# A change to a kernel

A Trainium2 kernel in raw Bass. Each change is traced through the code before it is run; then its result is given, and at the end why.

## The inputs

From the reference program:

~~~python
D_MODEL = 2048
BATCH = 1
SEQ = 256
DEPTH = 1
CTX_LEN = 256
GRID_W = 64
ATTN_HEADS = 8
ATTN_HEAD_DIM = 64
ATTN_VALUE_DIM = 2 * ATTN_HEAD_DIM
ATTN_WIDTH = ATTN_HEADS * ATTN_VALUE_DIM
QK_WIDTH = 2 * ATTN_HEADS * ATTN_HEAD_DIM
ROPE_THETA = 10000.0
Q_BLOCK = 128
POOL_WINDOWS = (2, 4, 8, 16)
POOL_GROUPS = len(POOL_WINDOWS)
POOL_WIDTH = D_MODEL // 2
POOL_GROUP_DIM = POOL_WIDTH // POOL_GROUPS
N_BRANCHES = 2
D_FF = 4 * D_MODEL
EPS = 1e-6
Q_OFF = 0
K_OFF = Q_OFF + QK_WIDTH
V_OFF = K_OFF + QK_WIDTH
P_OFF = V_OFF + ATTN_WIDTH
G_OFF = P_OFF + POOL_WIDTH
IN_WIDTH = G_OFF + N_BRANCHES * D_MODEL
DEPTH_2 = 2
N_MIXERS = 3
HEAD_DIM = 64
ROPE_DIM = HEAD_DIM // 4
ROPE_THETA_2 = 500000.0
NORM_EPS = 1e-5
A_HEADS = D_MODEL // HEAD_DIM
A_KV_HEADS = A_HEADS // 8
A_GROUP = A_HEADS // A_KV_HEADS
A_WIDTH = A_HEADS * HEAD_DIM
A_KV_WIDTH = A_KV_HEADS * HEAD_DIM
A_IN = 2 * A_WIDTH + 2 * A_KV_WIDTH
A_WINDOW = 128
A_QBLOCK = 128
B_HEADS = D_MODEL // HEAD_DIM
def setup_inputs(seed=0):
    out = dict(first_inputs(seed))
    for name, value in second_inputs(seed + 1).items():
        if name != "x":
            out[name + "_2"] = value
    return out
def setup_inputs(seed=0):
    import zlib
    import numpy as np
    out = dict(_drawn_inputs(seed))
    spreads = {}
    factors = {'q_norm_w': 4.414,
     'k_norm_w': 3.638,
     'lambda_q1': 8.0,
     'lambda_q2': 3.935,
     'norm_w_2': 8.0,
     'final_norm_w_2': 2.784,
     'a_sinks_2': 8.0,
     'b_cmp_k_pos_2': 8.0,
     'b_cmp_k_w1_2': 3.632,
     'b_cmp_k_w2_2': 3.637,
     'b_cmp_v_pos_2': 6.603}
    for name, (base, spread) in spreads.items():
        noise = np.random.default_rng([zlib.crc32(name.encode()), seed]).standard_normal(out[name].shape)
        drawn = base * np.exp(spread * noise) if base else spread * noise
        out[name] = __import__('jax').numpy.asarray(drawn.astype(out[name].dtype))
    for name, factor in factors.items():
        out[name] = (out[name] * factor).astype(out[name].dtype)
    return out
~~~

## The kernel

This version passes the check below. Parts that the changes do not touch are left out, as marked.

~~~python
from contextlib import ExitStack
import concourse.bass as bass
import concourse.mybir as mybir
import numpy as np
F32, F32R, I32 = mybir.dt.float32, mybir.dt.float32r, mybir.dt.int32
ACT = mybir.ActivationFunctionType
ALU = mybir.AluOpType
AX = mybir.AxisListType
P = 128
D = 2048
KT = D // P
NW = 512
UK = 4
L = 256
T = L // P
# ... lines 16 to 19 left out
HD = 64
KVG = 4
HG = 8
NC = 15
NEG = -1.0e30
# ... lines 25 to 59 left out
for _u in range(UNITS):
    LOADS += ["plain"] + LOADED_BEHIND[_u]
LOAD_OF_UNIT = [n for n, kind in enumerate(LOADS) if kind == "plain"]
LOAD_OF_COND = [n for n, kind in enumerate(LOADS) if kind == "mod"]
LOAD_OF_SUM = [n for n, kind in enumerate(LOADS) if kind == "sum"]
# ... lines 65 to 83 left out
STEPS = {0: ("turn", "b_kc"), 2: ("hidden", 0), 4: ("turn_hidden", 0), 5: ("out", 0), 6: ("turn", "b_vc"),
         7: ("turn", "b_q0"), 8: ("hidden", 1), 9: ("turn", "b_q1"), 10: ("turn_hidden", 1), 11: ("out", 1),
         12: ("turn", "b_ks"), 13: ("norm", 1), 14: ("turn", "b_kw"), 15: ("turn", "b_q2")}
def plus(base, step, i):
    return base if i is None else base + step * i
def dit_kernel(nc, a, out):
    ctx = ExitStack()
    sb = lambda n, s, d=F32: ctx.enter_context(nc.sbuf_tensor(n, s, d))
    sem = lambda n: ctx.enter_context(nc.semaphore(n))
    v3 = lambda ap, n: ap.rearrange("p (t n) -> p t n", n=n)
    raw = sb("raw", [P, 4, UK, NW])
    whi = sb("whi", [P, 2, UK, NW], F32R)
    wlo = sb("wlo", [P, 2, UK, NW], F32R)
    xhi = sb("xhi", [P, KT, L], F32R)
    xlo = sb("xlo", [P, KT, L], F32R)
    with nc.sbuf_tensor("hhi", [P, 8, L], F32R) as hhi, nc.sbuf_tensor("hlo", [P, 8, L], F32R) as hlo:
        pass
    qkv = sb("qkv", [P, 10240])
    with nc.sbuf_tensor("front", [P, 8192], F32), nc.sbuf_tensor("ghi", [P, KT, L], F32R) as ghi, \
            nc.sbuf_tensor("glo", [P, KT, L], F32R) as glo:
        pass
    with nc.sbuf_tensor("front2", [P, 12288], F32), nc.sbuf_tensor("chi", [P, 4, L], F32R) as chi, \
            nc.sbuf_tensor("clo", [P, 4, L], F32R) as clo:
# ... lines 107 to 114 left out
    scale_x, shift_x = sb("scale_x", [P, KT]), sb("shift_x", [P, KT])
# ... lines 116 to 126 left out
    mtmp = v3(big[:, 1024:2048], NW)
# ... lines 128 to 133 left out
    scale_ctx, shift_ctx = big[:, 3648:3664], big[:, 3664:3680]
# ... lines 135 to 144 left out
    dT = v3(res[:, 2048:4096], L)
# ... lines 146 to 150 left out
    heads = v3(res[:, 0:2048], L)
# ... lines 152 to 185 left out
    ATTN["a"].update(
        qT=queries_of(qT_a), kT=(kT_a, kT_a), gate=qkv[:, 6144:7168], half=4 * [qkv[:, 7168:8192]], norm=qkv[:, 9216:9472],
# ... lines 188 to 192 left out
    ATTN["b"].update(
        qT=queries_of(qT_b), kT=(kTs, kTw), gate=qkv[:, 9216:10240], half=half_b, norm=tab[:, 384:640],
# ... lines 195 to 204 left out
    hT, hT_wide = v3(z2[:, 0, 768:888], 60), v3(z2[:, 1, 0:960], 480)
    gT = qkv[:, 9984:10240]
    FLAT_TO = {"a_k": kT_a, "b_kc": kcT, "b_vc": kcT, "b_ks": kTs, "b_kw": kTw}
    for g in range(KVG):
        FLAT_TO[f"a_q{g}"], FLAT_TO[f"b_q{g}"] = qT_a[:, 1024 * g:1024 * (g + 1)], qT_b[:, 1024 * g:1024 * (g + 1)]
    fin_w, fin_junk = qkv[:, 3072:5120], v3(qkv[:, 5120:9216], D)
    acc = ctx.enter_context(nc.psum_tensor("acc", [P, 4, NW], F32))
    turn = ctx.enter_context(nc.psum_tensor("turn", [P, 2, NW], F32))
# ... lines 213 to 219 stand in the diff
    turned = sem("turned")
    hi_rounded, xt_ready = sem("hi_rounded"), sem("xt_ready")
    act_chain, dve_chain = sem("act_chain"), sem("dve_chain")
    params_in, setup_turned, cols_ready = sem("params_in"), sem("setup_turned"), sem("cols_ready")
    silu_exp, modw_ready, strips_ready = sem("silu_exp"), sem("modw_ready"), sem("strips_ready")
    sumsq_ready, mean_ready, rstd_ready = sem("sumsq_ready"), sem("mean_ready"), sem("rstd_ready")
    normed = sem("normed")
    modcol_ready, modcol_taken = sem("modcol_ready"), sem("modcol_taken")
    modrow_ready, bias_in, c_in, rows_in = sem("modrow_ready"), sem("bias_in"), sem("c_in"), sem("rows_in")
    ctx_in, first_params_in, b_mod_in = sem("ctx_in"), sem("first_params_in"), sem("b_mod_in")
    cond_ready, lam_done, sin_arg, sin_done = sem("cond_ready"), sem("lam_done"), sem("sin_arg"), sem("sin_done")
    lam_sum, half_set = sem("lam_sum"), sem("half_set")
    pool_in, pooled, pooled_copied = sem("pool_in"), sem("pooled"), sem("pooled_copied")
    slab_ready, slab_turned, slabT_ready = sem("slab_ready"), sem("slab_turned"), sem("slabT_ready")
    scores1, max1, exp1, attn1 = sem("scores1"), sem("max1"), sem("exp1"), sem("attn1")
    attn_turned, attnT_ready, head_out, head_done = sem("attn_turned"), sem("attnT_ready"), sem("head_out"), sem("head_done")
    head_sq = sem("head_sq")
    cond_summed, norm_columns, norm_taken = sem("cond_summed"), sem("norm_columns"), sem("norm_taken")
    y_done, y_ready, head_turned, headT_ready, up_hi, up_ready = (sem(n) for n in (
        "y_done", "y_ready", "head_turned", "headT_ready", "up_hi", "up_ready"))
    first_rows_done, first_rows_added = sem("first_rows_done"), sem("first_rows_added")
    x_in = [sem(f"x_in{n}") for n in range(4)]
    squared, res_done, norm_ready = (sem(n) for n in ("squared", "res_done", "norm_ready"))
    ctx_cond_ready, x_scaled = sem("ctx_cond_ready"), sem("x_scaled")
    zeroed, q_roped, sinks_set = sem("zeroed"), sem("q_roped"), sem("sinks_set")
    gT_ready, gates_turned = sem("gT_ready"), sem("gates_turned")
    weighted, final_act, final_dve = sem("weighted"), sem("final_act"), sem("final_dve")
    masks_in, roped, dup_ready, norm_set = (sem(n) for n in ("masks_in", "roped", "dup_ready", "norm_set"))
    flat_turned, flat_copied, norm_turned, norm_copied = (sem(n) for n in (
        "flat_turned", "flat_copied", "norm_turned", "norm_copied"))
    scored, topped, sink_set, exped, weighed, summed, round_summed, taken, gate_tanh, o_ready, o_hi = (sem(n) for n in (
        "scored", "topped", "sink_set", "exped", "weighed", "summed", "round_summed", "taken", "gate_tanh", "o_ready", "o_hi"))
    probs_turned = sem("probs_turned0"), sem("probs_turned1")
    probsT_ready = sem("probsT_act"), sem("probsT_dve")
    cmp_scored, cmp_topped, cmp_exped, cmp_weighed, cmp_pT_ready, v_wide_ready = (sem(n) for n in (
        "cmp_scored", "cmp_topped", "cmp_exped", "cmp_weighed", "cmp_pT_ready", "v_wide_ready"))
    cmp_w_in, blk_ready, hid_ready = (sem(n) for n in ("cmp_w_in", "blk_ready", "hid_ready"))
    gelu_x, gelu_arg, gelu_tanh, gelu_done, hT_turned, hT_ready, cmp_out, cmp_stored = (sem(n) for n in (
        "gelu_x", "gelu_arg", "gelu_tanh", "gelu_done", "hT_turned", "hT_ready", "cmp_out", "cmp_stored"))
    gated, fin_in, out_sent = sem("gated"), sem("fin_in"), sem("out_sent")
# ... lines 260 to 264 left out
        (quarter, n) = divmod(p, 12)
# ... lines 266 to 271 left out
    def chained(eng, signal):
        count = [0, 0]
        def link(ins, i=None):
            count[0] += 1
            ins.then_inc(signal, 1)
            eng.wait_ge(signal, plus(count[0], count[1], i))
        def looped(per, turns):
            count[1] = per
            start = count[0]
            def end():
                assert count[0] - start == per, (count[0] - start, per)
                count[0], count[1] = start + per * turns, 0
# ... lines 284 to 287 left out
    def _(sp):
        count = {"load": 0, "plain": 0, "mod": 0, "sum": 0}
        def load(kind, src, narrow=False):
            n = count["load"]
            assert LOADS[n] == kind
            count["load"], count[kind] = n + 1, count[kind] + 1
            if n >= 4:
                before = LOADS[0:n - 3]
                if before[-1] == "plain":
                    sp.wait_ge(lo_ready, 2 * before.count("plain"))
                elif before[-1] == "mod":
# ... lines 299 to 304 stand in the diff
            k, b = count["mod"] % 4, count["mod"] // 4
            c0 = (0 if b % 2 else D) + b // 2 * NW
            load("mod", a["w_mod"][k * 512:(k + 1) * 512, c0:c0 + NW])
        def load_summed():
            k, b = count["sum"] % 4, count["sum"] // 4
            c0 = 3 * D + b * NW if b < 8 else (2 * D, 5 * D)[(b - 8) // 4] + b % 4 * NW
            load("sum", a["w_mod"][k * 512:(k + 1) * 512, c0:c0 + NW])
        def load_unit(src, narrow=False):
            u = count["plain"]
            load("plain", src, narrow)
            for kind in LOADED_BEHIND[u]:
                if kind == "mod":
# ... lines 317 to 326 left out
        for c in range(CONDITIONS_FIRST):
            load_condition()
            if c == 3:
                sp.dma_start(res3, a["x"].rearrange("(t p) n -> p t n", p=P)).then_inc(rows_in, 16)
        for quarter in range(4):
            for b, (name, j) in enumerate(FRONT):
                c0 = FRONT_COLS[name] + j * NW
                load_unit(a["w_in"][quarter * 512:(quarter + 1) * 512, c0:c0 + NW])
                if (quarter, b) == (0, 2):
                    sp.dma_start(rows3, a["ctx"].rearrange("(t p) n -> p t n", p=P)).then_inc(ctx_in, 16)
# ... lines 337 to 362 left out
        assert count["load"] == len(LOADS)
        for t, half, through, n in ((0, 0, final_act, 1), (0, 1, final_act, 2), (1, 0, final_dve, 1), (1, 1, final_act, 3)):
            cols = slice(half * W1, (half + 1) * W1)
            sp.wait_ge(through, n)
            sp.dma_start(out[t * P:(t + 1) * P, cols], rows3[:, t, cols]).then_inc(out_sent, 16)
        sp.wait_ge(out_sent, 64)
    @block.gpsimd
    def _(pool):
# ... lines 371 to 386 left out
        for dst, src in first:
            pool.dma_start(dst, src).then_inc(first_params_in, 16)
# ... lines 389 to 399 left out
        for dst, src in small:
            slow = {"allow_slow_non_contiguous": True} if dst.dtype == I32 else {}
            pool.dma_start(dst, src, **slow).then_inc(params_in, 16)
# ... lines 403 to 454 left out
            root(RMS["final"] + t, 1, first=t)
    @block.scalar
    def _(act):
        for signal in (head_sq, exp1):
            act.sem_inc(signal, 1)
        link, looped = chained(act, act_chain)
        def split_halves(first, n, i=None, per=0, loads=0):
            loads = loads or per
# ... lines 463 to 469 stand in the diff
                    on = slice(half * UK // 2, (half + 1) * UK // 2)
                    act.activation(whi[:, k % 2, on], raw[:, n % 4, on], ACT.Copy).then_inc(hi_ready, 1)
        def split(u, n, i=None, per=0, loads=0):
            split_halves(2 * u, 2 * n, i, per, loads)
        def group_done(last, i=None, per=0):
            act.wait_ge(units_used, plus(2 * last + 2, 2 * per, i))
        def banks(g):
            return acc[:, 2 * (g % 2):2 * (g % 2) + 2, :]
        def build(g, k, dst, scale=None, shift=None, i=None, per=0):
            bank = turn[:, g % 2, :]
            act.wait_ge(turned, plus(g + 1, per, i))
            out2 = dst[:, k:k + 2, :].rearrange("p k n -> p (k n)")
            if scale is None:
                act.activation(out2, bank, ACT.Copy).then_inc(hi_rounded, 1)
            elif shift is None:
                for n in range(2):
                    ins = act.activation(dst[:, k + n, :], bank[:, n * L:(n + 1) * L], ACT.Copy, scale=scale(k + n))
                ins.then_inc(hi_rounded, 1)
            else:
                if g % 8 >= 2:
                    act.wait_ge(xt_ready, g - 1)
                for n in range(2):
                    ins = act.activation(mtmp[:, g % 2, n * L:(n + 1) * L], bank[:, n * L:(n + 1) * L],
                                         ACT.Identity, scale=scale(k + n), bias=shift(k + n))
                link(ins)
                act.activation(out2, mtmp[:, g % 2, :], ACT.Copy).then_inc(hi_rounded, 1)
# ... lines 496 to 502 left out
        act.activation(cols1[:, 96:128], aux[:, 0, 0:32], ACT.Copy).then_inc(cols_ready, 1)
# ... lines 504 to 509 left out
        def copy_front_condition(m):
            act.wait_ge(cond_used, 4 * m + 4)
            act.wait_ge(modcol_ready, 1 + m)
            act.activation(modrow1, aux[:, 0, :], ACT.Copy).then_inc(modrow_ready, 1)
        def front_build(n):
            quarter, rows, pair = n // 4, n // 2 % 2, n % 2
            scale, shift = ((scale_x, shift_x), (scale_ctx, shift_ctx))[rows]
            dst = (xhi[:, 4 * quarter + 2 * pair:4 * quarter + 2 * pair + 2, :], chi[:, 2 * pair:2 * pair + 2, :])[rows]
            act.wait_ge(turned, n + 1)
            act.wait_ge((cond_ready, ctx_cond_ready)[rows], quarter + 1)
            if n >= 2:
                act.wait_ge(xt_ready, n - 1)
            if rows:
                act.wait_ge(units_used, 16 * quarter)
            for c in range(2):
                kt = 4 * quarter + 2 * pair + c
                ins = act.activation(mtmp[:, n % 2, c * L:(c + 1) * L], turn[:, n % 2, c * L:(c + 1) * L], ACT.Identity,
                                     scale=scale[:, kt:kt + 1], bias=shift[:, kt:kt + 1])
# ... lines 528 to 535 stand in the diff
        copy_front_condition(0)
        act.wait_ge(setup_turned, 2)
        act.activation(cols1[:, 0:96], turn[:, 0, 0:96], ACT.Copy)
        act.activation(big[:, 2304:2688], turn[:, 1, 0:384], ACT.Copy)
        act.activation(sinks[:, :], turn[:, 1, 384:416], ACT.Copy)
        act.activation(cols2[:, :], turn[:, 0, P:P + V_END], ACT.Copy).then_inc(cols_ready, 1)
        act.wait_ge(rows_in, 16)
        for i in range(T):
# ... lines 544 to 549 left out
        for quarter in range(4):
            for b in range(8):
# ... lines 552 to 583 left out
                if quarter == 3 and b in (3, 4):
                    for n in range(2 * (b - 3), 2 * (b - 3) + 2):
                        act.wait_ge(pooled, n + 1)
                        act.activation(dT[:, 2 * n:2 * n + 2, :].rearrange("p k n -> p (k n)"), turn[:, n % 2, :], ACT.Copy)\
                           .then_inc(pooled_copied, 1)
        u0, g0 = UNIT["att"], GROUP["att"]
        def copy_pool(g):
            act.wait_ge(y_done, g + 1)
            for d in range(2):
                ins = act.activation(dT[:, 2 * g + d, :], acc[:, 3, d * L:(d + 1) * L], ACT.Copy,
                                     scale=cols2[:, V_POOL + 2 * g + d:V_POOL + 2 * g + d + 1])
            ins.then_inc(y_ready, 1)
        def copy_head(h):
            act.wait_ge(head_turned, h + 1)
            act.activation(heads[:, h, :], aux[:, 1, 256:512], ACT.Copy, scale=cols2[:, V_SUBLN:V_SUBLN + 1]).then_inc(headT_ready, 1)
        def round_up(g):
            src = dT[:, 2 * g:2 * g + 2, :] if g < 4 else heads[:, 2 * g - 8:2 * g - 6, :]
# ... lines 601 to 605 left out
            act.activation(xhi[:, 2 * g:2 * g + 2, :], src, ACT.Copy).then_inc(up_hi, 1)
        for h in range(HEADS1):
            act.wait_ge(slab_turned, 1 + (h + 1))
            act.activation(slabT, aux_flat[:, 0:768], ACT.Copy).then_inc(slabT_ready, 1)
            def exponentials(t):
                act.wait_ge(max1, plus(t + 1, T, h))
                for c in range(2):
                    ins = act.activation(prob[:, c, :], turn[:, c, :], ACT.Exp, scale=HD ** -0.5,
                                         bias=lam[:, c:c + 1], accum_out=lam[:, 2 + c:3 + c])
                ins.then_inc(exp1, 1)
            def copy_probs(t):
                act.wait_ge(attn_turned, plus(t + 1, T, h))
                act.activation(probT, aux[:, 0, :], ACT.Copy).then_inc(attnT_ready, 1)
            def copy_output(t):
                act.wait_ge(head_out, plus(t + 1, T, h))
                act.activation(orow[:, t, :], acc[:, 2, 0:VD], ACT.Copy).then_inc(head_sq, 1)
# ... lines 622 to 638 left out
            act.activation(gates[:, :, h * NW:(h + 1) * NW], banks(0), ACT.Tanh, scale=0.5).then_inc(acc_freed, 1)
# ... lines 640 to 663 left out
        def build_rows(g, t, k, dst):
# ... lines 665 to 667 left out
            for n in range(4):
                on = slice(n * P, (n + 1) * P)
                ins = act.activation(mtmp[:, g % 2, on], turn[:, g % 2, on], ACT.Identity, scale=scale_x[:, k + n:k + n + 1],
                                     bias=shift_x[:, k + n:k + n + 1])
            link(ins)
            act.activation(dst[:, k:k + 4, t * P:(t + 1) * P], v3(mtmp[:, g % 2, :], P), ACT.Copy).then_inc(hi_rounded, 1)
# ... lines 674 to 683 left out
        build_rows(0, 0, 0, xhi)
        split_halves(u0 + 2, 1)
        squares(3, GROUP["wo"] + 3, rows3, (1,))
        build_rows(1, 0, 4, xhi)
        split_halves(u0 + 3, 1)
        build_rows(2, 1, 0, xhi)
        build_rows(3, 1, 4, xhi)
        for g in range(4, 8):
            build(BUILD["mlp"] + g, 2 * g, xhi, lambda k: scale_x[:, k:k + 1], lambda k: shift_x[:, k:k + 1])
            if g < 6:
                split_halves(u0 + g, 1)
        def quarter(e, u0, b0, loads=16):
# ... lines 696 to 710 left out
            for n in range(4):
                split(u0 + 10 + 2 * n, 1, e, 16, loads)
                if e is None and n:
                    for g in (2 * n - 2, 2 * n - 1):
                        build(BUILD["a"] + g, 2 * g, xhi, norm_a)
# ... lines 716 to 721 left out
        def scaled(dst, src, func, scale):
            for t in range(T):
                ins = act.activation(dst[:, t], src[:, t], func, scale=scale[:, t:t + 1])
# ... lines 725 to 732 left out
        def copy_turned(name):
            act.wait_ge(flat_turned, FLAT[name] + 1)
            act.activation(FLAT_TO[name], turn_flat, ACT.Copy).then_inc(flat_copied, 1)
        def copy_norm(n, at):
            act.wait_ge(norm_turned, n + 1)
            act.activation(at["norm"], aux[:, 1, 0:L], ACT.Copy).then_inc(norm_copied, 1)
        u0 = UNIT["a_in"]
        for g in range(5):
            if g == 0:
                split_halves(2 * u0 + 4, 3)
                for n in (6, 7):
                    build(BUILD["a"] + n, 2 * n, xhi, norm_a)
# ... lines 745 to 754 left out
            if g == 0:
                act.wait_ge(norm_ready, 1)
                scaled(kv_a, banks(0), ACT.Copy, norm).then_inc(acc_freed, 1)
            else:
                scaled(q2[:, :, (g - 1) * NW:g * NW], banks(g), ACT.Copy, norm_q).then_inc(acc_freed, 1)
        def attention(name):
# ... lines 761 to 764 left out
            def exponentials(q):
# ... lines 766 to 770 left out
                for c in range(2):
                    for u in range(2):
# ... lines 773 to 775 left out
                        ins = act.activation(x, x, ACT.Exp, scale=-1.0, bias=m8[:, q % 2, k:k + 1],
                                             accum_out=s8[:, q % 2, k:k + 1])
                ins.then_inc(exped, 1)
            def copy_probs(q):
# ... lines 780 to 783 left out
                act.activation(at["probT"][q % 2][:, 0:2 * keys], turn[:, 0, 0:2 * keys], ACT.Copy).then_inc(probsT_ready[0], 1)
            def gate_tanhs(g):
                act.wait_ge(acc_freed, GROUP[at["z"]] + g + 1)
                act.wait_ge(taken, r0 + 2 * g)
                act.activation(at["gate"], at["half"][g], ACT.Tanh).then_inc(gate_tanh, 1)
            def outputs(n):
                g, t = divmod(n, T)
                act.wait_ge(taken, r0 + n + 1)
                act.activation(ghi[:, 4 * g:4 * g + 4, t * P:(t + 1) * P], v3(at["o"][n], P), ACT.Copy).then_inc(o_hi, 1)
# ... lines 793 to 795 left out
            for q in range(ns + 3):
# ... lines 797 to 800 left out
                elif q == ns:
# ... lines 802 to 814 left out
        for i in range(3, 16):
            split(UNIT["a_out"] + i + 2, 1)
            for g in NEXT_ROWS.get(i, ()):
                build(BUILD["b"] + g, 2 * g, xhi, norm_b)
        u0, g0 = UNIT["b_att"], GROUP["b_att"]
        for n in range(4):
            if n == 0:
                split(u0 + 2, 1)
                for g in (6, 7):
                    build(BUILD["b"] + g, 2 * g, xhi, norm_b)
# ... lines 825 to 831 left out
            if n < 3:
                scaled(kv6[:, :, n * NW:(n + 1) * NW], banks(g0 + n), ACT.Copy, norm).then_inc(acc_freed, 1)
            else:
                act.activation(gT, banks(g0 + 3)[:, 0, 0:L], ACT.Copy).then_inc(gT_ready, 1)
        def step(kind, n):
            if kind == "turn":
                copy_turned(n)
            elif kind == "norm":
                copy_norm(n, ATTN["b"])
            elif kind == "hidden":
                act.wait_ge(hid_ready, n + 1)
                act.activation(hx, aux[HD:HD + 60, 0, 0:256], ACT.Copy).then_inc(gelu_x, 1)
                act.wait_ge(gelu_arg, n + 1)
                act.activation(hy, hy, ACT.Tanh, scale=0.7978845608028654).then_inc(gelu_tanh, 1)
            elif kind == "turn_hidden":
                act.wait_ge(hT_turned, n + 1)
                if n == 0:
                    act.activation(hT, v3(aux[:, 1, 0:120], 60), ACT.Copy).then_inc(hT_ready, 1)
                else:
                    for k in range(2):
                        src = aux[:, 1, k * 60:(k + 1) * 60].rearrange("p (g n) -> p g n", g=KVG)
                        ins = act.activation(hT_wide[:, k, :].rearrange("p (g h n) -> p g h n", g=KVG, h=HG),
                                             src.unsqueeze(2).to_broadcast([P, KVG, HG, NC]), ACT.Copy)
                    ins.then_inc(hT_ready, 1)
            elif kind == "out":
                act.wait_ge(cmp_out, n + 1)
                if n == 0:
                    for c in range(2):
                        on = slice(c * HD, (c + 1) * HD)
                        ins = act.activation(kc_pair[on, :, c, :], aux[on, 0, 0:60].rearrange("p (g n) -> p g n", g=KVG), ACT.Copy)
                    ins.then_inc(cmp_stored, 1)
                else:
                    act.activation(v_all, aux[0:HG * NC, 0, 0:256], ACT.Copy).then_inc(cmp_stored, 1)
        for u in range(16):
            split(u0 + 13 + u + 2, 1)
            if u == 0:
                act.wait_ge(gates_turned, 1)
                scaled(gate_b, v3(banks(g0 + 3)[:, 1, 0:L], P)[:, :, 0:B_GATES], ACT.Sigmoid, norm).then_inc(acc_freed, 1)
            if u in STEPS:
                step(*STEPS[u])
            if u % 4 == 3:
                group_done(u0 + 13 + u)
                scaled(q2[:, :, u // 4 * NW:(u // 4 + 1) * NW], banks(g0 + u // 4), ACT.Copy, norm_q).then_inc(acc_freed, 1)
# ... lines 875 to 879 left out
        for t in range(T):
# ... lines 881 to 883 left out
            for half in range(t, 2):
                part = rows3[:, t, half * W1:(half + 1) * W1]
                act.activation(part, part, ACT.Copy, scale=rstd[:, t:t + 1]).then_inc(final_act, 1)
    @block.vector
    def _(dve):
        dve.sem_inc(modcol_taken, 1)
        link, looped = chained(dve, dve_chain)
        bc = lambda ap, shape: ap.to_broadcast(shape)
        def split_halves(first, n, i=None, per=0):
            for k, half in ((h // 2, h % 2) for h in range(first, first + n)):
                if k < UNITS:
                    on = slice(half * UK // 2, (half + 1) * UK // 2)
                    dve.wait_ge(hi_ready, plus(2 * k + 1 + half, 2 * per, i))
                    dve.tensor_tensor(wlo[:, k % 2, on], raw[:, LOAD_OF_UNIT[k] % 4, on], whi[:, k % 2, on].bitcast(F32), ALU.subtract)\
# ... lines 898 to 904 left out
        def build(g, k, hi, lo, scale=None, shift=False, i=None, per=0):
            dve.wait_ge(hi_rounded, plus(g + 1, per, i))
            bank = turn[:, g % 2, :]
            flat = lambda x: x[:, k:k + 2, :].rearrange("p k n -> p (k n)")
            if shift:
                dve.tensor_tensor(flat(lo), mtmp[:, g % 2, :], flat(hi).bitcast(F32), ALU.subtract).then_inc(xt_ready, 1)
            elif scale is None:
                dve.tensor_tensor(flat(lo), bank, flat(hi).bitcast(F32), ALU.subtract).then_inc(xt_ready, 1)
            else:
                for n in range(2):
                    ins = dve.scalar_tensor_tensor(lo[:, k + n, :], bank[:, n * L:(n + 1) * L], scale(k + n),
                                                   hi[:, k + n, :].bitcast(F32), ALU.mult, ALU.subtract)
                ins.then_inc(xt_ready, 1)
        def left_operand_of_conditions():
            sc = silu_c[:, :, :].rearrange("p c k -> p k c")
            dve.memset(cflat[:, 2 * KT:], 0.0).then_inc(modw_ready, 1)
            dve.tensor_copy(cvec, sc).then_inc(modw_ready, 1)
# ... lines 922 to 927 left out
        dve.wait_ge(c_in, 48)
        dve.tensor_copy(strips.rearrange("p (n k) -> p n k", k=4), ident[:, :].rearrange("p (k n) -> p n k", k=4))\
           .then_inc(strips_ready, 1)
        def first_mean(t0):
            dve.wait_ge(sumsq_ready, t0 + T)
            dve.tensor_scalar(mean[:, t0:t0 + T], lam[:, 4 + t0:4 + t0 + T], 1.0 / D, EPS1, ALU.mult, ALU.add).then_inc(mean_ready, 1)
        def first_norm(t0):
            dve.wait_ge(rstd_ready, t0 // T + 1)
# ... lines 936 to 968 stand in the diff
            dve.wait_ge(hi_rounded, n + 1)
            flat = lambda x: x[:, to:to + 2, :].rearrange("p k n -> p (k n)")
            dve.tensor_tensor(flat(lo), mtmp[:, n % 2, :], flat(hi).bitcast(F32), ALU.subtract).then_inc(xt_ready, 1)
        def add_product(p):
            front_done(dve, p)
            dve.wait_ge(acc_freed, p - 11)
            dst = front_destination(p)
            dve.tensor_tensor(dst, banks(p), dst, ALU.add).then_inc(acc_freed, 1)
        def tables():
            dve.wait_ge(params_in, 16 * SMALL)
            for n in range(2):
                ins = dve.tensor_tensor_reduce(out=big[:, 3680:3744], in0=lamv[:, 2 * n, :], in1=lamv[:, 2 * n + 1, :], scale=1.0,
# ... lines 981 to 1005 left out
        def mean_squares(h, i):
            src = qk6[:, :, bass.ds(h * P, P)]
            link(dve.tensor_tensor(slab, src, src, ALU.mult), i)
            link(dve.tensor_reduce(mean[:, 0:12], slab.rearrange("p s (c d) -> p (s c) d", c=2), AX.X, ALU.add), i)
            dve.tensor_scalar(mean[:, 0:12], mean[:, 0:12], 1.0 / HD, EPS1, ALU.mult, ALU.add).then_inc(mean_ready, 1)
        def rotate(h, i, root):
            src = qk6[:, :, bass.ds(h * P, P)]
            dve.wait_ge(rstd_ready, root)
            link(dve.tensor_tensor(pairs_of(slab), pairs_of(src),
# ... lines 1015 to 1024 left out
        def sum_rows(total, c, k, tiles, i=None):
            n = LOAD_OF_SUM[c]
            if tiles[0] == 0:
                dve.wait_ge(raw_in[n % 4], plus(16 * (n // 4 + 1), 80, i))
            for kk in tiles:
                kt = UK * k + kk
                x = cflat[:, 2 * kt:2 * kt + 1]
                if kt == 0:
                    ins = dve.tensor_scalar(total, raw[:, n % 4, kk], x, None, ALU.mult)
                else:
                    ins = dve.scalar_tensor_tensor(total, raw[:, n % 4, kk], x, total, ALU.mult, ALU.add)
                if kk < UK - 1:
                    link(ins, i)
            if tiles[-1] == UK - 1:
                ins.then_inc(cond_summed, 1)
                dve.wait_ge(cond_summed, plus(c + 1, 4, i))
        norm_summed = 0
        def sum_for_norm(count):
            for c in range(norm_summed, norm_summed + count):
                if c >= 8 and c % 4 == 0:
                    dve.wait_ge(norm_columns, c // 4 - 1)
# ... lines 1046 to 1059 stand in the diff
                products = [12 * quarter + p for p, (c, _) in enumerate(FRONT_PRODUCTS[quarter]) if c == b]
                sums = FRONT_SUMS[quarter][b]
                if quarter < 3 and b == COLUMNS_AT + 1:
                    take_front_condition(2 * (quarter + 1))
                if (quarter, b) == (0, 2):
                    first_mean(T)
                    first_norm(T)
                norm_summed = sum_for_norm(min(sums, 1))
# ... lines 1068 to 1100 left out
        def low_up(g):
            dve.wait_ge(up_hi, g + 1)
            src = dT[:, 2 * g:2 * g + 2, :] if g < 4 else heads[:, 2 * g - 8:2 * g - 6, :]
            dve.tensor_tensor(xlo[:, 2 * g:2 * g + 2, :], src, xhi[:, 2 * g:2 * g + 2, :].bitcast(F32), ALU.subtract).then_inc(up_ready, 1)
        def head(h, i, squares=True, last=False):
            def maximum(t):
                dve.wait_ge(scores1, plus(t + 1, T, h))
                link(dve.tensor_reduce(lam[:, 0:2], turn[:, :, :], AX.X, ALU.max), i)
# ... lines 1109 to 1115 left out
            def output(t):
                root = RMS["att1"] + (2 if last else 3) + t
                dve.wait_ge(head_sq, 1 + (plus(t + 1, T, h)))
                link(dve.tensor_tensor_reduce(out=osq, in0=orow[:, t, :], in1=orow[:, t, :], scale=1.0, scalar=0.0, op0=ALU.mult,
# ... lines 1120 to 1161 left out
        link(dve.tensor_tensor(scale_x[:, :], mc[:, 0, 16:32], cols1[:, 64:80], ALU.add))
        link(dve.scalar_tensor_tensor(scale_x[:, :], scale_x[:, :], 1.0, cols2[:, V_NORM2:V_NORM2 + KT], ALU.add, ALU.mult))
        dve.tensor_tensor(shift_x[:, :], mc[:, 0, 0:16], cols1[:, 48:64], ALU.add).then_inc(cond_ready, 1)
        low_up(7)
        def add_condition(b):
# ... lines 1167 to 1170 left out
            dve.tensor_tensor(part, aux[:, 1 if b < 4 else b % 2, :], part, ALU.add).then_inc(modcol_taken, 1)
# ... lines 1172 to 1174 left out
        def split_and_sum(u, c):
            for half in range(2):
                sum_rows(gate_sum[c // 4 % 2], SUM["gates"] + c, c % 4, (2 * half, 2 * half + 1))
                split_halves(2 * u + half, 1)
# ... lines 1179 to 1197 left out
        for n in range(4):
# ... lines 1199 to 1215 left out
            dve.wait_ge(modcol_taken, 1 + CONDITIONS1 + n + 1)
# ... lines 1217 to 1232 left out
        def build_rows(g, t, k):
            tok = slice(t * P, (t + 1) * P)
            dve.wait_ge(hi_rounded, BUILD["mlp"] + g + 1)
            dve.tensor_tensor(xlo[:, k:k + 4, tok], v3(mtmp[:, g % 2, :], P), xhi[:, k:k + 4, tok].bitcast(F32), ALU.subtract)\
# ... lines 1237 to 1258 left out
        for g in range(4, 8):
            build(BUILD["mlp"] + g, 2 * g, xhi, xlo, shift=True)
# ... lines 1261 to 1264 left out
        def quarter(e, u0, g0, b0, s0, last=False, conditions=False):
            def split_with_condition(u, k):
                for half in range(2):
                    split_halves(2 * u + half, 1, e, 16)
                    if conditions:
                        sum_rows(cond_sum[:, bass.ds(e * NW, NW)], SUM["mlp"] + k, k, (2 * half, 2 * half + 1), e)
# ... lines 1271 to 1294 left out
            for n in range(4):
# ... lines 1296 to 1299 left out
                if last and n:
                    for g in (2 * n - 2, 2 * n - 1):
                        build(BUILD["a"] + g, 2 * g, xhi, xlo, norm_a)
# ... lines 1303 to 1309 left out
                if last:
                    dve.wait_ge(modcol_taken, 1 + CONDITIONS1 + 8)
# ... lines 1312 to 1348 left out
        def twice(src):
            src = src.rearrange("p t (g d) -> p t g d", g=KVG)
            dve.tensor_copy(kdup[:, :, :, 0:HD], src)
            dve.tensor_copy(kdup[:, :, :, HD:P], src).then_inc(dup_ready, 1)
# ... lines 1353 to 1368 left out
        def attention(name):
# ... lines 1370 to 1374 left out
            def half_gate(g):
                group_done(UNIT[at["z"]] + 4 * g + 3)
                dve.wait_ge(norm_copied, z0 // KVG + 1)
                dve.tensor_tensor(v3(at["half"][g], L), acc[:, 2:4, :].rearrange("p b (c n) -> p (b c) n", c=2),
                                  bc(at["norm"].unsqueeze(1), [P, 4, L]), ALU.mult).then_inc(acc_freed, 1)
# ... lines 1380 to 1382 left out
            def maxima(q):
# ... lines 1384 to 1391 left out
                for c in range(2):
                    for u in range(2):
                        k = 2 * c + u
                        h = g * HG + 4 * i + 2 * u + c
                        dve.tensor_tensor_reduce(out=prob[:, c, u, :], in0=acc[:, c, u * keys:(u + 1) * keys], in1=at["masks"][t],
                                                 scale=-1.0, scalar=sinks[:, h:h + 1] if name == "a" else -3 * NEG, op0=ALU.add,
# ... lines 1398 to 1411 left out
            def copy_probs(q):
# ... lines 1413 to 1416 left out
                dve.tensor_copy(at["probT"][q % 2][:, 512:512 + 2 * keys], turn[:, 1, 0:2 * keys]).then_inc(probsT_ready[1], 1)
# ... lines 1418 to 1431 left out
            def compressed_maxima(n):
                t = n % T
                sc = heads_cmp(cmp_p[n % 2])
# ... lines 1435 to 1441 left out
                dve.tensor_tensor(sc, sc, bc(cmp_m.unsqueeze(2), [P, HG, NC]), ALU.subtract).then_inc(cmp_topped, 1)
            def compressed_weights(n):
                g, t = divmod(n, T)
                sc = heads_cmp(cmp_p[n % 2])
# ... lines 1446 to 1450 left out
                dve.tensor_tensor(sc, sc, bc(cmp_s.unsqueeze(2), [P, HG, NC]), ALU.mult).then_inc(cmp_weighed, 1)
# ... lines 1452 to 1573 left out
    def _(pe):
        for signal, n in ((modcol_ready, 1), (slab_turned, 1)):
            pe.sem_inc(signal, n)
        def multiply(u, k, k_units, bank0, k_first=0, hi=xhi, lo=xlo, i=None, per=0, tiles=range(UK), used=True, tile=lambda kt: kt,
                     rows=range(T), rounded=None):
            for half in range(2):
# ... lines 1580 to 1582 left out
                if pair[0] % 2 == 0:
                    pe.wait_ge(hi_ready, plus(2 * u + 1 + half, 2 * per, i))
                if rounded is not None:
                    pe.wait_ge(hi_rounded, rounded)
                for x, w in ((hi, whi), (lo, whi), (hi, wlo)):
                    if w is wlo and pair[0] % 2 == 0:
                        pe.wait_ge(lo_ready, plus(2 * u + 1 + half, 2 * per, i))
# ... lines 1590 to 1614 left out
        def condition(c, k, bank):
            n = LOAD_OF_COND[c]
            pe.wait_ge(raw_in[n % 4], 16 * (n // 4 + 1))
# ... lines 1618 to 1626 left out
        def front_columns(m):
            pe.wait_ge(modrow_ready, m + 1)
            pe.wait_ge(modcol_taken, 1 + m)
# ... lines 1630 to 1632 left out
        def norm_column(g, columns):
            pe.wait_ge(cond_summed, 4 * g + 4)
            pe.wait_ge(modcol_taken, 1 + columns)
# ... lines 1636 to 1639 left out
        def front_rows(n):
            quarter, src, pair = n // 4, (res3, rows3)[n // 2 % 2], n % 2
# ... lines 1642 to 1648 left out
        def turn_rows(name, src, pairs=range(8), i=None, per=0, ready=None):
# ... lines 1650 to 1662 left out
        def first_group(name, build, src, hi=xhi, lo=xlo, ready=None):
# ... lines 1664 to 1690 left out
        pe.matmul(turn[:, 1, 0:416], sel[0:1, 0:P], param_row, start=True, stop=True).then_inc(setup_turned, 1)
# ... lines 1692 to 1711 left out
        for p, (quarter, (b, rows)) in enumerate((q, x) for q in range(4) for x in FRONT_PRODUCTS[q]):
# ... lines 1713 to 1826 left out
        def sum_rows(b):
            pe.wait_ge(cond_summed, SUM["gates"] + (4 * b + 4 if b < 4 else 32))
            pe.wait_ge(modcol_taken, 1 + CONDITIONS1 + (b if b < 4 else b - 1))
# ... lines 1830 to 1888 left out
        def quarter(e, u0, g0, b0, s0, first=False, last=False):
# ... lines 1890 to 2089 left out
        through = lambda g: pe.wait_ge(acc_freed, GROUP["a_out"] + g // 2 + 1)
# ... lines 2091 to 2167 left out
def shape_constants():
# ... lines 2169 to 2180 left out
    half = HD // 2
# ... lines 2182 to 2193 left out
    k1, k2 = np.arange(P), np.arange(L)
# ... lines 2195 to 2231 left out
~~~

## The check

Each version is built for the chip and then run in the instruction-level simulator with its race detector on. The run must end, and the outputs must be finite and agree with the reference within bounds. A version can fail by a data race, a semaphore race, a deadlock, NaN or inf, wrong values, a read of memory that it has not written, or a refusal by the build. The simulator fills memory that was never written with NaN and refuses most reads of bytes that still belong to an earlier tile.

## Change 1, to the kernel above

~~~diff
--- before.py
+++ after.py
@@ -213,7 +213,7 @@
     aux = ctx.enter_context(nc.psum_tensor("aux", [P, 2, NW], F32))
     aux_flat = aux[:, :, :].rearrange("p b n -> p (b n)")
     turn_flat = turn[:, :, :].rearrange("p b n -> p (b n)")
-    raw_in = [sem(f"raw_in{i}") for i in range(4)]
+    raw_in, first_half_in = [sem(f"raw_in{i}") for i in range(4)], sem("first_half_in")
     hi_ready, lo_ready = sem("hi_ready"), sem("lo_ready")
     units_used, cond_used, shared_done = sem("units_used"), sem("cond_used"), sem("shared_done")
     acc_freed = sem("acc_freed")
@@ -299,6 +299,10 @@
                     sp.wait_ge(cond_used, before.count("mod"))
                 else:
                     sp.wait_ge(cond_summed, before.count("sum"))
+            if kind == "plain" and count["plain"] == 1:
+                for k, signal in ((0, first_half_in), (2, raw_in[n % 4])):
+                    sp.dma_start(raw[:, n % 4, k:k + 2], src.rearrange("(k p) n -> p k n", p=P)[:, k:k + 2]).then_inc(signal, 16)
+                return
             to = raw[:, n % 4].rearrange("p k (c n) -> p (k c) n", n=P) if narrow else raw[:, n % 4]
             sp.dma_start(to, src.rearrange("(k p) n -> p k n", p=P)).then_inc(raw_in[n % 4], 16)
         def load_condition():
@@ -463,7 +467,9 @@
             for k, half in ((h // 2, h % 2) for h in range(first, first + n)):
                 if k < UNITS:
                     n = LOAD_OF_UNIT[k]
-                    if half == 0:
+                    if k == half == 0:
+                        act.wait_ge(first_half_in, 16)
+                    elif half == 0 or k == 0:
                         act.wait_ge(raw_in[n % 4], plus(16 * (n // 4 + 1), 4 * loads, i))
                     if k >= 2:
                         act.wait_ge(units_used, plus(2 * k - 3 + half, 2 * per, i))
@@ -528,8 +534,13 @@
             link(ins)
             act.activation(dst.rearrange("p k n -> p (k n)"), mtmp[:, n % 2, :], ACT.Copy).then_inc(hi_rounded, 1)
         def round_scaled(n):
-            act.wait_ge(x_scaled, n + 1)
-            act.activation(xhi[:, 2 * n:2 * n + 2, :].rearrange("p k n -> p (k n)"), mtmp[:, n, :], ACT.Copy).then_inc(hi_rounded, 1)
+            act.wait_ge(cond_ready, 1)
+            if n == 1:
+                act.wait_ge(x_scaled, 1)
+            for k in range(2 * n, 2 * n + 2):
+                ins = act.activation(xhi[:, k, :], turn[:, n, (k % 2) * L:(k % 2 + 1) * L], ACT.Identity, scale=scale_x[:, k:k + 1],
+                                     bias=shift_x[:, k:k + 1])
+            ins.then_inc(hi_rounded, 1)
         def take_product(p):
             front_done(act, p)
             act.activation(front_destination(p), banks(p), ACT.Copy).then_inc(acc_freed, 1)
@@ -936,33 +947,36 @@
             for i in range(t0, t0 + T):
                 part = arena[:, i * D:(i + 1) * D]
                 dve.tensor_scalar(part, part, rstd[:, i:i + 1], None, ALU.mult).then_inc(normed, 1)
-        first_mean(0)
-        first_norm(0)
         mc = modcol[:, :].rearrange("p (s c) -> p c s", c=2)
         def scales(k0, c):
             k1 = k0 + 4
-            sc, sh = ((scale_x, shift_x), (scale_ctx, shift_ctx))[c]
+            sc = (scale_x, scale_ctx)[c]
             link(dve.tensor_tensor(sc[:, k0:k1], mc[:, c, 16 + k0:16 + k1], cols1[:, 16 + k0:16 + k1], ALU.add))
             link(dve.scalar_tensor_tensor(sc[:, k0:k1], sc[:, k0:k1], 1.0, cols2[:, V_NORM1 + k0:V_NORM1 + k1], ALU.add, ALU.mult))
+        def shifts(k0, c):
+            k1 = k0 + 4
+            sh = (shift_x, shift_ctx)[c]
             dve.tensor_tensor(sh[:, k0:k1], mc[:, c, k0:k1], cols1[:, k0:k1], ALU.add).then_inc((cond_ready, ctx_cond_ready)[c], 1)
         def scale_rows(n):
             dve.wait_ge(turned, n + 1)
+            if n == 0:
+                dve.wait_ge(hi_rounded, 1)
             for k in range(2 * n, 2 * n + 2):
                 ins = dve.tensor_scalar(mtmp[:, n, (k % 2) * L:(k % 2 + 1) * L], turn[:, n, (k % 2) * L:(k % 2 + 1) * L],
                                         scale_x[:, k:k + 1], shift_x[:, k:k + 1], ALU.mult, ALU.add)
             ins.then_inc(x_scaled, 1)
+            dve.wait_ge(x_scaled, 2 - n)
         def take_front_condition(m):
             quarter, shift = divmod(m, 2)
             at = (0 if shift else 32) + 8 * quarter
             dve.wait_ge(modcol_ready, 1 + m + 1)
             dve.tensor_reduce(modcol[:, at:at + 8].rearrange("p (s c) -> p s c", c=2),
                               aux[:, 1, 0:32].rearrange("p (s c k) -> p s c k", s=4, c=2), AX.X, ALU.add).then_inc(modcol_taken, 1)
-            if shift:
-                dve.wait_ge(modcol_taken, 1 + m + 1)
+            dve.wait_ge(modcol_taken, 1 + m + 1)
+            if m == 0:
                 dve.wait_ge(cols_ready, 2)
-                scales(4 * quarter, 0)
-                if quarter:
-                    scales(4 * quarter, 1)
+            for c in range(2):
+                (shifts if shift else scales)(4 * quarter, c)
         def front_build(n):
             to = 2 * (n % 2) + (0 if n // 2 % 2 else 4 * (n // 4))
             hi, lo = (chi, clo) if n // 2 % 2 else (xhi, xlo)
@@ -1046,14 +1060,15 @@
                 sum_rows(norm_sums[c // 4], SUM["norm"] + c, c % 4, range(UK))
             return norm_summed + count
         take_front_condition(0)
+        first_mean(0)
+        first_norm(0)
         take_front_condition(1)
         dve.wait_ge(cond_ready, 1)
+        scale_rows(1)
         scale_rows(0)
-        scale_rows(1)
         front_build(0)
         split_halves(0, 1)
         front_build(1)
-        scales(0, 1)
         split_halves(1, 3)
         for quarter in range(4):
             for b in range(8):
~~~

### Trace

1. Hunks in order.
- Semaphores: adds `first_half_in` beside `raw_in`.
- Sync `load`: the first plain load becomes two DMAs, `raw[:, n % 4, 0:2]` on `first_half_in` and `raw[:, n % 4, 2:4]` on `raw_in[n % 4]`.
- Scalar `split_halves`: for unit 0, half 0 waits `first_half_in`, half 1 waits `raw_in`.
- Scalar `round_scaled(n)`: reads PSUM `turn[:, n]` with `scale_x`/`shift_x` and writes `xhi`, instead of copying `mtmp`. It waits `cond_ready` 1, and for n = 1 also `x_scaled` 1.
- Vector: `first_mean(0)`/`first_norm(0)` leave this place. `scales` splits into `scales` and `shifts`. `scale_rows` gains a `hi_rounded` wait for n = 0 and a final `x_scaled` wait. `take_front_condition` waits `modcol_taken` for each m and does both c.
- Vector start: order becomes take(0), mean and norm, take(1), `scale_rows(1)`, `scale_rows(0)`; the late `scales(0, 1)` goes.

2. First load. `count[kind]` is incremented before the test, so `count["plain"] == 1` names unit 0 only. The wait on the old slot user stands above the new branch and covers both DMAs. The source slice is `[P, 2, 512]`, the destination `raw[:, n % 4, k:k + 2]` is `[P, 2, 512]`. Unit 0 is loaded by `load_unit(a["w_in"]...)` without `narrow`, so the early return skips nothing needed.

3. Does `raw_in[n % 4]` keep its count? The load gives it 16 once, from the second half, so 16·(n//4+1) stays right for all later loads. The first half has its own semaphore, so two DMAs in flight never fill one count together. The Trainium skill (DMA: Bandwidth & Descriptors) says that only the full 16 means all data has landed, and that DMAs sharing a semaphore can satisfy each other's waits; that does not arise here.

4. Readers of unit 0. Scalar half 0 reads `raw[..., 0:2]` after `first_half_in` 16, half 1 reads 2:4 after `raw_in`. Vector reads each half after `hi_ready` 1 and 2. The next load of the slot waits `lo_ready` 2·count, which is after both subtractions. `k == half == 0` is true only for k = 0, half = 0; for k = 0, half = 1 the `elif` is taken; other units behave as before.

5. Conditions. For m = 0: `modcol_ready` 2, reduce into `modcol[:, 32:40]`, `modcol_taken` goes 1 to 2, and the wait is 1+0+1 = 2. Then `cols_ready` 2 and scales of columns 0:4 for c = 0, 1, reading `mc[:, c, 16:20]`, which is exactly s = 16..19. For m = 1: reduce into 0:8, taken 3, wait 3, shifts read `mc[:, c, 0:4]`. For m = 7: quarter 3, at = 24, taken 9, wait 9, columns 12:16. `cond_ready` and `ctx_cond_ready` each still gain one per quarter, matching `quarter + 1` in the front builds. Both operations of `scales` are linked, so the multiplier is complete before `shifts` signals.

6. Does the earlier `scales(0, 1)` write hit live bytes? `scale_ctx` is `big[:, 3648:3664]` and `shift_ctx` 3664:3680. Printed neighbours in `big` are `mtmp` 1024:2048, setup 2304:2688 and the reduce junk 3680:3744, all disjoint. Other tenants of `big` are in omitted lines.

7. Is there a cycle from delaying `first_norm(0)`? It now follows `modcol_ready` 2, which needs `front_columns(0)`, which needs `modrow_ready` 1. Scalar gives that first, before its `rows_in` wait. `cols_ready` 2 is also given before `rows_in`. A cycle needs PE to put `front_rows(0)` before `front_columns(0)`; those PE lines are left out. Take(1) needs conditions after that and `copy_front_condition(1)`.

8. PSUM banks in the scaling stage. Vector `scale_rows(1)` reads bank `turn` 1 while Scalar `round_scaled(0)` reads bank `turn` 0. Then Vector waits `hi_rounded` 1 before reading bank 0, and Scalar waits `x_scaled` 1 before reading bank 1. The PSUM page counts even read against read in one bank and quadrant as a collision; both exchanges are closed by these two waits. `x_scaled` is 1 after n = 1 (wait 2−1 = 1) and 2 after n = 0 (wait 2). No cycle: `round_scaled(0)` depends on `cond_ready`, not on Vector's later work.

9. `mtmp` is written by Vector and read by Vector's `front_build(0)`/`(1)` after both `x_scaled` waits and `hi_rounded` 1 and 2. Scalar's `front_build(2)` writes `mtmp` bank 0 only after `xt_ready` 1.

10. Can PE overwrite `turn` bank 0 after `hi_rounded` 1, before Vector's now later read? `front_rows(2)` turns `rows3` (2//2 % 2 = 1), the context rows. Their normalization is `first_norm(T)` at (0, 2), issued by Vector after `scale_rows(0)` and its `x_scaled` 2 wait. Correct context data therefore requires a `normed` count above 2, which lies after the bank read. Bank 1, for n = 3, is the same.

11. Removed wait: `round_scaled(0)` once followed `x_scaled` 1, which followed `turned` 1. Now, inside `round_scaled(0)`, only `cond_ready` 1 precedes its read of `turn[:, 0]`. Does that imply `turned` 1? `cond_ready` follows `modcol_ready` 3, the signal of `front_columns(1)` on PE. If `front_rows(0)` is issued before `front_columns(1)`, it is complete, since the TensorE page says matmuls complete in program order. If it is issued after, Scalar reads too early. The order sits in omitted lines 1692-1711. Load order puts x right behind condition 3, and Vector normalizes between take(0) and take(1), which fits the first order but does not prove it. For n = 1, `x_scaled` 1 implies `turned` 2.

12. Values and legality. `xhi` is the rounded Identity affine with `[P, 1]` scale and bias, read from PSUM and written to SBUF as F32R, all legal on Scalar. `xlo` is Vector's affine minus `xhi`, so hi + lo reproduces Vector's value; a last-bit difference between engines falls into `xlo`. `scale_x`/`shift_x` columns 0:4 are complete at `cond_ready` 1.

13. Weighing. The counts, banks and halves close. The riskiest access is Scalar's read of `turn[:, 0]` under `act.wait_ge(cond_ready, 1)`, ordered through `front_columns(1)` if PE turns x first. Second is the omitted placement of `front_columns(0)`. No printed line shows a fault; the forecast is a pass, with a data race as the main alternative.

Verdict before the run: it passes the check (chance of passing: 70 in 100).

### Result

The version passed the check. It also gave the right result on a Trainium2 chip.

## Why change 1 passed

A near version failed with a data race:

~~~text
PsumBankConflict: PSUM bank conflict (core 0): DVE READ(turn) and the earlier Activation READ(turn) both use PSUM bank 4, partitions 0-31, and nothing orders them: the earlier instruction is Activation instruction #18 and engine DVE is only synchronized with Activation instructions through #15.
Prior Instruction I-1105 : ACT Activation out=[dt.float32r@xhi_set+256:[[4096, 128], [1, 256]]] in=[dt.float32@turn_set+256:[[1024, 128], [1, 256]], dt.float32@shift_x_set+1:[[16, 128], [1, 1]], dt.float32@scale_x_set+1:[[16, 128], [1, 1]], 0] func=ActivationFunctionType.Identity  update:S[hi_rounded]++1
[cut]
~~~

From that version to this one:

~~~diff
--- before.py
+++ after.py
@@ -241,5 +241,5 @@
     x_in = [sem(f"x_in{n}") for n in range(4)]
     squared, res_done, norm_ready = (sem(n) for n in ("squared", "res_done", "norm_ready"))
-    ctx_cond_ready = sem("ctx_cond_ready")
+    ctx_cond_ready, x_scaled = sem("ctx_cond_ready"), sem("x_scaled")
     zeroed, q_roped, sinks_set = sem("zeroed"), sem("q_roped"), sem("sinks_set")
     gT_ready, gates_turned = sem("gT_ready"), sem("gates_turned")
@@ -536,4 +536,6 @@
         def round_scaled(n):
             act.wait_ge(cond_ready, 1)
+            if n == 1:
+                act.wait_ge(x_scaled, 1)
             for k in range(2 * n, 2 * n + 2):
                 ins = act.activation(xhi[:, k, :], turn[:, n, (k % 2) * L:(k % 2 + 1) * L], ACT.Identity, scale=scale_x[:, k:k + 1],
@@ -958,8 +960,11 @@
         def scale_rows(n):
             dve.wait_ge(turned, n + 1)
+            if n == 0:
+                dve.wait_ge(hi_rounded, 1)
             for k in range(2 * n, 2 * n + 2):
                 ins = dve.tensor_scalar(mtmp[:, n, (k % 2) * L:(k % 2 + 1) * L], turn[:, n, (k % 2) * L:(k % 2 + 1) * L],
                                         scale_x[:, k:k + 1], shift_x[:, k:k + 1], ALU.mult, ALU.add)
-            link(ins)
+            ins.then_inc(x_scaled, 1)
+            dve.wait_ge(x_scaled, 2 - n)
         def take_front_condition(m):
             quarter, shift = divmod(m, 2)
@@ -1060,6 +1065,6 @@
         take_front_condition(1)
         dve.wait_ge(cond_ready, 1)
+        scale_rows(1)
         scale_rows(0)
-        scale_rows(1)
         front_build(0)
         split_halves(0, 1)
~~~

The place that could most easily break is the pair of readers of `turn`. Scalar's `round_scaled` now reads the same PSUM bank that Vector's `scale_rows` reads, and both engines start from `cond_ready` 1. The PSUM page and the message agree on the rule: two engines' accesses to one bank and quadrant, reads against reads included, must be ordered.

The near version shows what is prevented. Its message names Scalar's Identity activation with input `turn_set+256` and `shift_x_set+1`. That is the k = 1 instruction of `round_scaled(0)`, in bank 4, the first bank of `turn` after the four of `acc`. The Vector read is likely `scale_rows(0)`, which there came first and had no wait on that activation.

In this version the banks are taken crosswise. Vector reads the second bank with `scale_rows(1)` while Scalar reads the first. `dve.wait_ge(hi_rounded, 1)` then holds `scale_rows(0)` until the very activation in the message has incremented `hi_rounded`. In the other direction, `act.wait_ge(x_scaled, 1)` holds `round_scaled(1)` until `scale_rows(1)` is complete.

There is no cycle: `round_scaled(0)` waits for nothing that Vector does after `cond_ready`, and `scale_rows(1)` does not wait for Scalar's rounding. The new `dve.wait_ge(x_scaled, 2 - n)` replaces the completion wait of `link(ins)`, so `mtmp` is complete before `front_build` reads it.

The trace in hindsight. The forecast was right. Step 8 decided it: it set Scalar's and Vector's reads of each `turn` bank against each other and closed both directions with `hi_rounded` 1 and `x_scaled` 1, the lines that the near version lacked. 

Steps 7, 10 and 11 rested partly on left-out lines: where PE issues `front_rows` and `front_columns`, what waits `front_rows` carries, and where Scalar calls `copy_front_condition(1)`. The clean run shows that no deadlock arises from the later `first_norm(0)`. It also shows that the checker found Scalar's read of the first `turn` bank ordered after PE's write, the open doubt of step 11. Step 6's left-out tenants of `big` raised no race either.

To carry over. When an engine stops reading a staged copy and reads the PSUM bank that another engine also reads, check that the two reads of each bank are ordered by a semaphore in one direction, and that the crossed waits form no cycle.
